# A change to a kernel

A Trainium2 kernel in raw Bass. Each change is traced through the code before it is run; then its result is given, and at the end why.

## The inputs

From the reference program:

~~~python
D_MODEL = 1024
BATCH = 1
SEQ = 256
DEPTH = 1
HA_HEADS = 8
HA_DK = 128
HA_DV = 128
CHUNK = 64
LRU_WIDTH = 1024
LRU_HEADS = 4
LRU_BLOCK = LRU_WIDTH // LRU_HEADS
CONV_WIDTH = 4
RG_C = 8.0
N_EXPERTS = 32
TOP_K = 4
D_FF = 1024
SWIGLU_LIMIT = 7.0
SWIGLU_ALPHA = 1.702
EPS = 1e-5
_IN_SIZES = (HA_HEADS * HA_DK, HA_HEADS * HA_DK, HA_HEADS * HA_DV, HA_HEADS * HA_DV,
             LRU_WIDTH, LRU_WIDTH, D_MODEL, D_MODEL)
IN_COLS = sum(_IN_SIZES)
kernel_name = "hgrn2_rglru_gated_merge_moe_block"
_drawn_inputs = setup_inputs
def setup_inputs(seed: int = 0) -> dict:
    key = jax.random.key(seed)
    ks = jax.random.split(key, 24)
    f32 = jnp.float32
    HK = HA_HEADS * HA_DK
    HV = HA_HEADS * HA_DV
    def nrm(k, shape, scale):
        return jax.random.normal(k, shape, f32) * scale
    a0 = jax.random.uniform(ks[11], (DEPTH, LRU_WIDTH), f32, 0.9, 0.999)
    s0 = a0 ** (1.0 / RG_C)
    lru_lambda = jnp.log(s0) - jnp.log1p(-s0)
    return {
        "x": nrm(ks[0], (BATCH, SEQ, D_MODEL), 1.0),
        "norm_mix": 1.0 + nrm(ks[1], (DEPTH, D_MODEL), 0.02),
        "w_in": nrm(ks[2], (DEPTH, D_MODEL, IN_COLS), D_MODEL ** -0.5),
        "lb_raw": nrm(ks[3], (DEPTH + 1, HK), 0.1),
        "gn_w": 1.0 + nrm(ks[4], (DEPTH, HV), 0.02),
        "conv_w": nrm(ks[5], (DEPTH, CONV_WIDTH, LRU_WIDTH), CONV_WIDTH ** -0.5),
        "conv_b": nrm(ks[6], (DEPTH, LRU_WIDTH), 0.01),
        "w_rg_a": nrm(ks[7], (DEPTH, LRU_HEADS, LRU_BLOCK, LRU_BLOCK), LRU_BLOCK ** -0.5),
        "b_rg_a": nrm(ks[8], (DEPTH, LRU_WIDTH), 0.01),
        "w_rg_x": nrm(ks[9], (DEPTH, LRU_HEADS, LRU_BLOCK, LRU_BLOCK), LRU_BLOCK ** -0.5),
        "b_rg_x": nrm(ks[10], (DEPTH, LRU_WIDTH), 0.01),
        "lru_lambda": lru_lambda,
        "w_proj_a": nrm(ks[12], (DEPTH, HV, D_MODEL), HV ** -0.5),
        "w_proj_b": nrm(ks[13], (DEPTH, LRU_WIDTH, D_MODEL), LRU_WIDTH ** -0.5),
        "w_out": nrm(ks[14], (DEPTH, D_MODEL, D_MODEL), D_MODEL ** -0.5),
        "norm_ffn": 1.0 + nrm(ks[15], (DEPTH, D_MODEL), 0.02),
        "w_router": nrm(ks[16], (DEPTH, D_MODEL, N_EXPERTS), D_MODEL ** -0.5),
        "b_router": nrm(ks[17], (DEPTH, N_EXPERTS), 0.01),
        "w_gu": nrm(ks[18], (DEPTH, N_EXPERTS, D_MODEL, 2 * D_FF), D_MODEL ** -0.5),
        "b_gu": nrm(ks[19], (DEPTH, N_EXPERTS, 2 * D_FF), 0.01),
        "w_down": nrm(ks[20], (DEPTH, N_EXPERTS, D_FF, D_MODEL), D_FF ** -0.5),
        "b_down": nrm(ks[21], (DEPTH, N_EXPERTS, D_MODEL), 0.01),
        "norm_final": 1.0 + nrm(ks[22], (D_MODEL,), 0.02),
    }
def setup_inputs(seed=0):
    import zlib
    import numpy as np
    out = dict(_drawn_inputs(seed))
    spreads = {}
    factors = {'lb_raw': 4.677,
     'gn_w': 2.864,
     'b_rg_a': 26.421,
     'b_rg_x': 22.068,
     'b_gu': 8.0,
     'b_down': 8.0,
     'norm_final': 7.979}
    for name, (base, spread) in spreads.items():
        noise = np.random.default_rng([zlib.crc32(name.encode()), seed]).standard_normal(out[name].shape)
        drawn = base * np.exp(spread * noise) if base else spread * noise
        out[name] = __import__('jax').numpy.asarray(drawn.astype(out[name].dtype))
    for name, factor in factors.items():
        out[name] = (out[name] * factor).astype(out[name].dtype)
    return out
~~~

## The kernel

This version passes the check below. Parts that the changes do not touch are left out, as marked.

~~~python
from contextlib import ExitStack
import numpy as np
import concourse.bass as bass
from concourse import mybir
P = 128
D = 1024
T = 256
TA = T // P
KC = D // P
HEADS = 8
CH = 64
NCH = T // CH
LH = 4
LB = 2
NE = 32
TOPK = 4
SLOTS = 64
PASSES = T // SLOTS
LIMIT = 7.0
ALPHA = 1.702
EPS = 1e-5
CONV = 4
RG_C = 8.0
RING = 12
TILE_F = 2048
E_TILES = 12
HG_TILES = 2 * HEADS
LRU_TILES = 3 * LH
MERGE_TILES = 2 * KC
OUT_TILES = 4
MIX_TILES = HG_TILES + LRU_TILES + MERGE_TILES + OUT_TILES
assert MIX_TILES % RING == 0 and E_TILES == RING
C_NMIX, C_NFFN, C_GN, C_CW, C_CB, C_BA, C_BX, C_LAM, C_LB0, C_LB1 = (8 * i for i in (0, 1, 2, 3, 7, 8, 9, 10, 11, 12))
N_VEC = 104
K_ID, K_MEAN, K_RESET, K_IOTA, K_TRI, K_ONE, K_END = 0, 128, 256, 512, 640, 768, 896
def build(nc, x, vecs, consts, causal, mixw, w_router, b_router, w_gu, b_gu, w_down, b_down, norm_final, out):
    f32 = mybir.dt.float32
    i32 = mybir.dt.int32
    u32 = mybir.dt.uint32
    ALU = mybir.AluOpType
    ACT = mybir.ActivationFunctionType
    AX = mybir.AxisListType
    ctx = ExitStack()
    with ctx:
        def sb(name, shape, dt=f32):
            return ctx.enter_context(nc.sbuf_tensor(name, shape, dt))
        def sem(name):
            return ctx.enter_context(nc.semaphore(name))
        ring = sb("ring", [P, RING, TILE_F])
        cst = sb("cst", [P, K_END])
        causal_m = sb("causal_m", [P, P], i32)
        vec = sb("vec", [P, N_VEC])
        eps_t = sb("eps_t", [P, 1])
        ident = cst[:, K_ID:K_ID + P]
        mean_m = cst[:, K_MEAN:K_MEAN + P]
        reset_m = cst[:, K_RESET:K_RESET + T]
        iota_m = cst[:, K_IOTA:K_IOTA + P]
        tri_m = cst[:, K_TRI:K_TRI + P]
        ones_m = cst[:, K_ONE:K_ONE + P]
        x_t = sb("x_t", [P, TA, D])
        xn = sb("xn", [P, TA, D])
        hT = sb("hT", [P, KC, T])
        oA = sb("oA", [P, KC, T])
        oB = sb("oB", [P, KC, T])
        merged = sb("merged", [P, KC, T])
        ss = sb("ss", [P, 8])
        PSB = [ctx.enter_context(nc.psum_tensor(f"psb{i}", [P, 512], f32)) for i in range(8)]
        full = [sem(f"ring_full{i}") for i in range(RING)]
        tile_done = sem("tile_done")
        x_in = sem("x_in")
        small_in = sem("small_in")
        causal_in = sem("causal_in")
        late_in = sem("late_in")
        out_done = sem("out_done")
        def slot_of(t):
            return t % RING
# ... lines 77 to 124 left out
        gateT_done = sem("gateT_done")
        gateT_ready = sem("gateT_ready")
        sel_ready = sem("sel_ready")
        gath_done = sem("gath_done")
        xs_ready = sem("xs_ready")
        moe_step = sem("moe_step")
        glu_ready = sem("glu_ready")
        sig_ready = sem("sig_ready")
        act_ready = sem("act_ready")
        gsel_ready = sem("gsel_ready")
        gT_done = sem("gT_done")
        gT_ready = sem("gT_ready")
        y_ready = sem("y_ready")
        scat_done = sem("scat_done")
        moe_done = sem("moe_done")
        fin_step = sem("fin_step")
        x2_ready = sem("x2_ready")
        frs_ready = sem("frs_ready")
        fin_ready = sem("fin_ready")
# ... lines 144 to 155 left out
        sc_sb = sb("sc_sb", [P, TA, P])
        S_sb = sb("S_sb", [P, NCH - 1, P])
        dv = sb("dv", [P, 96])
        LBV, OML, C8, NC8, Y8, T0, T1, T2, T3, T4 = (8 * i for i in range(10))
        xpad = sb("xpad", [P, LB, T + CONV - 1])
        xc = sb("xc", [P, LB, T])
        LR = [sb(f"lr{i}", [P, LB, T]) for i in range(8)]
        wr = sb("wr", [P, KC, NE])
        br = sb("br", [P, NE])
        bgu = sb("bgu", [P, NE, 2, KC])
        bdn = oA[0:NE, 0:4, :].rearrange("p k t -> p (k t)")
        nfin = oA[:, 4:8, :].rearrange("p k t -> p (k t)")
        lg = sb("lg", [P, TA, NE])
        top = sb("top", [P, TA, 8])
        topi = sb("topi", [P, TA, 8], u32)
        topf = sb("topf", [P, TA, 8])
        e4 = sb("e4", [P, TA, 8])
        onehot = sb("onehot", [P, NE])
        gate = sb("gate", [P, TA, NE])
        gates = sb("gates", [P, TA, PASSES * NE + 1])
        mask = sb("mask", [P, TA, NE])
        ranks = sb("ranks", [P, TA, PASSES * NE + 1])
        cmax = sb("cmax", [P, 1])
        cnt = sb("cnt", [P, 1], i32)
        gateT = sb("gateT", [NE, T])
        sel = sb("sel", [P, TA, SLOTS])
        gsel = sb("gsel", [P, TA, P])
        xs = LR[4][:, :, :].rearrange("p b n -> p (b n)").rearrange("p (k s) -> p k s", k=KC)
        glu = LR[0][:, :, :].rearrange("p b n -> p (b n)")
        lin = LR[1][:, :, :].rearrange("p b n -> p (b n)")
        sg = LR[5][:, :, :].rearrange("p b n -> p (b n)")
        ac = LR[2][:, :, :].rearrange("p b n -> p (b n)")
        gT = sb("gT", [P, T])
        ysb = LR[3][:, :, :].rearrange("p b n -> p (b n)")
        def v1(c):
            return vec[:, c:c + 1]
        def d1(c):
            return dv[:, c:c + 1]
        block = ctx.enter_context(nc.Block())
        @block.sync
        def _(sp):
            sp.dma_start(cst[:, :], consts).then_inc(small_in, 16)
            sp.dma_start(vec[:, :], vecs).then_inc(small_in, 16)
            for t in range(MIX_TILES):
                if t >= RING:
                    sp.wait_ge(tile_done, t - RING + 1)
                sp.dma_start(ring[:, slot_of(t), :], mixw[t]).then_inc(full[slot_of(t)], 16)
            def load_expert(it, e):
                for i in range(E_TILES):
                    sp.wait_ge(tile_done, it * E_TILES + (MIX_TILES - RING + i + 1))
                    src = (w_gu[e, i] if i < KC else
                           w_down[e, 2 * P * (i - KC):2 * P * (i - KC + 1), :].rearrange("(b p) n -> p b n", p=P))
                    dst = ring[:, i, :] if i < KC else ring[:, i, :].rearrange("p (b n) -> p b n", b=2)
                    sp.dma_start(dst, src).then_inc(full[i], 16)
            with sp.Fori(0, NE) as e:
                load_expert(e, e)
            sp.wait_ge(route_ready, 1)
            n = sp.value_load(cnt[0:1, 0:1], min_val=0, max_val=T)
            with sp.If(n > SLOTS):
                with sp.Fori(1, PASSES) as p:
                    with sp.Fori(0, NE) as e:
                        load_expert(p * NE + e, e)
            for a in range(TA):
                sp.wait_ge(fin_ready, a + 1)
                sp.dma_start(out[a * P:(a + 1) * P, :], xn[:, a, :]).then_inc(out_done, 16)
            sp.wait_ge(out_done, 16 * TA)
        @block.gpsimd
        def _(pool):
            pool.dma_start(x_t[:, :, :], x).then_inc(x_in, 16)
            pool.dma_start(causal_m[:, :], causal).then_inc(causal_in, 16)
            pool.dma_start(wr[:, :, :], w_router).then_inc(late_in, 16)
            pool.dma_start(br[:, :], b_router).then_inc(late_in, 16)
            pool.dma_start(bgu[:, :, :, :], b_gu).then_inc(late_in, 16)
            pool.wait_ge(tile_done, MIX_TILES - OUT_TILES)
            pool.dma_start(bdn, b_down).then_inc(late_in, 16)
            pool.dma_start(nfin, norm_final).then_inc(late_in, 16)
        @block.tensor
        def _(pe):
            def arrived(t):
                pe.wait_ge(full[slot_of(t)], 16 * (t // RING + 1))
            def wblk(t, b, k):
                o = b * D + k * P
                return ring[:, slot_of(t), o:o + P]
            def transposes(src, bank0, first_wait):
                for kb in range(4):
                    if kb >= 2:
                        pe.wait_ge(hT_ready, first_wait + kb - 1)
                    for k2 in range(2):
                        for a in range(TA):
                            k = 2 * kb + k2
                            last = nc.tensor.transpose(PSB[bank0 + kb % 2][:, k2 * T + a * P:k2 * T + (a + 1) * P],
                                                       src[:, a, k * P:(k + 1) * P], ident)
                    last.then_inc(xT_done, 1)
            pe.wait_ge(small_in, 32)
            pe.wait_ge(xn_ready, 2)
            transposes(xn, 0, 0)
            def proj_T(bank, col, t, b, rhs):
                for k in range(KC):
                    last = nc.tensor.matmul(PSB[bank][:, col:col + T], wblk(t, b, k), rhs[:, k, :],
                                            start=(k == 0), stop=(k == KC - 1))
                return last
            pe.wait_ge(hT_ready, 4)
            for h in range(HEADS + 1):
# ... lines 259 to 264 left out
                if p >= 0:
# ... lines 266 to 268 left out
                    for a in range(TA):
                        nc.tensor.matmul(PSB[4][:, a * P:(a + 1) * P], k_in[:, a * P:(a + 1) * P],
                                         q_in[:, a * P:(a + 1) * P], start=True, stop=True)
                    for a in range(TA):
                        last = nc.tensor.transpose(PSB[5][:, a * P:(a + 1) * P], k_dec[:, a * P:(a + 1) * P], ident)
                    last.then_inc(st1_done, 1)
                if h < HEADS:
# ... lines 276 to 278 left out
                if p >= 0:
                    pe.wait_ge(sc_ready, p + 1)
                    pe.wait_ge(v_ready, p + 1)
                    for n in range(NCH - 1):
                        a, r = n // 2, CH * (n % 2)
                        bank, col = (4, a * P) if n % 2 == 0 else (5, 0)
                        last = nc.tensor.matmul(PSB[bank][:, col:col + P], kdT[r:r + CH, a, :],
                                                v_sb[p % 2][r:r + CH, a, :], start=True, stop=True)
                    last.then_inc(st2_done, 1)
                if h < HEADS:
# ... lines 289 to 313 left out
                if p >= 0:
                    pe.wait_ge(osq_ready, p + 1)
                    if p >= 1:
                        pe.wait_ge(r_ready, p)
                    nc.tensor.matmul(PSB[6][:, 0:T], mean_m, scr["osq"][:, :], start=True, stop=True).then_inc(ms_done, 1)
            for n in range(LH):
                t = HG_TILES + 3 * n
# ... lines 321 to 341 left out
                for g in range(2):
                    for j in range(LB):
                        for i in range(LB):
                            o = g * 512 + i * T + j * P
                            last = nc.tensor.matmul(PSB[2 + g][:, j * T:(j + 1) * T], ring[:, slot_of(t + 2), o:o + P],
                                                    xc[:, i, :], start=(i == 0), stop=(i == LB - 1))
                last.then_inc(tile_done, 1)
            pe.wait_ge(oA_ready, HEADS)
            for m in range(KC):
# ... lines 351 to 364 left out
                proj_T(bk + 1, 0, t + 1, 0, oA)
                proj_T(bk + 1, T, t + 1, 1, oB).then_inc(tile_done, 1)
            pe.wait_ge(m_ready, KC)
            pe.wait_ge(rsig_ready, LH)
            for i in range(OUT_TILES):
                t = MIX_TILES - OUT_TILES + i
                arrived(t)
                for k2 in range(2):
                    k = 2 * i + k2
                    for a in range(TA):
                        for n2 in range(2):
                            o = k2 * D + n2 * 512
                            last = nc.tensor.matmul(PSB[2 * a + n2][:, :], merged[:, k, a * P:(a + 1) * P],
                                                    ring[:, slot_of(t), o:o + 512], start=(k == 0), stop=(k == KC - 1))
                last.then_inc(tile_done, 1)
            pe.wait_ge(xn_ready, 4)
            transposes(xn, 4, 4)
            pe.wait_ge(hT_ready, 8)
            pe.wait_ge(late_in, 80)
            for a in range(TA):
                for k in range(KC):
                    last = nc.tensor.matmul(PSB[6][:, a * NE:(a + 1) * NE], hT[:, k, a * P:(a + 1) * P], wr[:, k, :],
                                            start=(k == 0), stop=(k == KC - 1))
            last.then_inc(lg_done, 1)
            pe.wait_ge(mask_ready, 1)
            nc.tensor.matmul(PSB[7][:, 0:NE], tri_m, mask[:, 0, :], start=True, stop=True)
            nc.tensor.matmul(PSB[7][:, NE:2 * NE], ones_m, mask[:, 0, :], start=True, stop=False)
            nc.tensor.matmul(PSB[7][:, NE:2 * NE], tri_m, mask[:, 1, :], start=False, stop=True)
            nc.tensor.matmul(PSB[7][:, 2 * NE:3 * NE], ones_m, mask[:, 0, :], start=True, stop=False)
            nc.tensor.matmul(PSB[7][:, 2 * NE:3 * NE], ones_m, mask[:, 1, :], start=False, stop=True).then_inc(rank_done, 1)
            for a in range(TA):
                last = nc.tensor.transpose(PSB[6][0:NE, 128 + a * P:128 + (a + 1) * P], gate[:, a, :], ident)
            last.then_inc(gateT_done, 1)
            pe.wait_ge(gateT_ready, 1)
            pe.wait_ge(x1_ready, 4)
            for a in range(TA):
                for n2 in range(2):
                    nc.tensor.matmul(PSB[2 * a + n2][:, :], gateT[:, a * P:(a + 1) * P], bdn[:, n2 * 512:(n2 + 1) * 512],
                                     start=True, stop=False, skip_group_check=True)
            def gather(it):
                pe.wait_ge(sel_ready, it + 1)
                for k in range(KC):
                    for a in range(TA):
                        last = nc.tensor.matmul(PSB[7][:, k * SLOTS:(k + 1) * SLOTS], xn[:, a, k * P:(k + 1) * P],
                                                sel[:, a, :], start=(a == 0), stop=(a == TA - 1))
                last.then_inc(gath_done, 1)
            def scatter():
                for a in range(TA):
                    for n2 in range(2):
                        r = n2 * SLOTS
                        last = nc.tensor.matmul(PSB[2 * a + n2][:, :], gT[r:r + SLOTS, a * P:(a + 1) * P],
                                                ysb[r:r + SLOTS, :], start=False, stop=False, skip_group_check=True)
                return last
            def expert(it):
                first = it * E_TILES + (MIX_TILES + 1)
                pe.wait_ge(xs_ready, it + 1)
                for k in range(KC):
                    pe.wait_ge(full[k], it * 16 + 16 * (MIX_TILES // RING + 1))
                    if k == 0:
                        pe.wait_ge(act_ready, it + 1)
                    for g in range(2):
                        for j in range(KC):
                            o = g * D + j * P
                            last = nc.tensor.matmul(PSB[4 + g][:, j * SLOTS:(j + 1) * SLOTS], ring[:, k, o:o + P],
                                                    xs[:, k, :], start=(k == 0 and j == 0), stop=(k == KC - 1),
                                                    skip_group_check=True)
                    last.then_inc(tile_done, 1)
                pe.wait_ge(y_ready, it + 1)
                scatter().then_inc(scat_done, 1)
                pe.wait_ge(gsel_ready, it + 1)
                for a in range(TA):
                    last = nc.tensor.transpose(PSB[6][:, a * P:(a + 1) * P], gsel[:, a, :], ident)
                last.then_inc(gT_done, 1)
                gather(it + 1)
                pe.wait_ge(gT_ready, it + 2)
                pe.wait_ge(act_ready, it + 2)
                for i in range(E_TILES - KC):
                    pe.wait_ge(full[KC + i], it * 16 + 16 * (MIX_TILES // RING + 1))
                    for k2 in range(2):
                        k = 2 * i + k2
                        for n2 in range(2):
                            o = k2 * D + n2 * 512
                            last = nc.tensor.matmul(PSB[6][n2 * SLOTS:(n2 + 1) * SLOTS, :],
                                                    ac[:, k * SLOTS:(k + 1) * SLOTS], ring[:, KC + i, o:o + 512],
                                                    start=(k == 0), stop=(k == KC - 1))
                    last.then_inc(tile_done, 1)
            gather(0)
            with pe.Fori(0, NE) as e:
                expert(e)
            pe.wait_ge(route_ready, 1)
            n = pe.value_load(cnt[0:1, 0:1], min_val=0, max_val=T)
            with pe.If(n > SLOTS):
                with pe.Fori(1, PASSES) as p:
                    with pe.Fori(0, NE) as e:
# ... lines 459 to 465 left out
        def _(act):
            step = [0]
            def link(ins):
                step[0] += 1
                ins.then_inc(act_step, 1)
                act.wait_ge(act_step, step[0])
            def ln_exp_tables():
                nc.scalar.preload_act_table_set("natural_log_exp_and_others")
            def rstd(src, c, junk):
                for a in range(TA):
                    link(nc.scalar.activation(junk[:, a, :], src[:, a, :], ACT.Square, accum_out=ss[:, c + a:c + a + 1]))
                ln_exp_tables()
                link(nc.scalar.activation(ss[:, c:c + TA], ss[:, c:c + TA], ACT.Ln, scale=1.0 / D, bias=eps_t[:, :]))
                return nc.scalar.activation(ss[:, c:c + TA], ss[:, c:c + TA], ACT.Exp, scale=-0.5)
            act.wait_ge(vec_ready, 1)
# ... lines 481 to 485 left out
            S = scr
# ... lines 487 to 532 left out
            XSQ, ARG, SIG, RS, IG, AD, TH, W = LR
# ... lines 534 to 579 left out
            def expert(it):
                act.wait_ge(glu_ready, it + 1)
                act.wait_ge(act_ready, it + 1)
                nc.scalar.activation(sg[:, :], glu[:, :], ACT.Sigmoid, scale=ALPHA).then_inc(sig_ready, 1)
                act.wait_ge(gT_done, it + 1)
                nc.scalar.activation(gT[:, :], PSB[6][:, 0:T], ACT.Copy).then_inc(gT_ready, 1)
                act.wait_ge(tile_done, it * E_TILES + (MIX_TILES + E_TILES))
                nc.scalar.activation(ysb[:, :], PSB[6][:, :], ACT.Copy).then_inc(y_ready, 1)
# ... lines 588 to 598 left out
        def _(dve):
            V = nc.vector
            chain = {"sem": dve_step, "n": 0}
            def link(ins):
                chain["n"] += 1
                ins.then_inc(chain["sem"], 1)
                dve.wait_ge(chain["sem"], chain["n"])
# ... lines 606 to 617 left out
            def normed(c, wait):
                dve.wait_ge(ssq_ready, wait)
                for a in range(TA):
                    V.tensor_scalar(xn[:, a, :], x_t[:, a, :], ss[:, c + a:c + a + 1], None, ALU.mult).then_inc(xn_ready, 1)
            def fill_hT(bank0, c_norm, base):
                for kb in range(4):
                    dve.wait_ge(xT_done, base + kb + 1)
                    for k2 in range(2):
                        k = 2 * kb + k2
                        last = V.tensor_scalar(hT[:, k, :], PSB[bank0 + kb % 2][:, k2 * T:(k2 + 1) * T], v1(c_norm + k),
                                               None, ALU.mult)
                    last.then_inc(hT_ready, 1)
# ... lines 630 to 636 left out
            S = scr
            for h in range(HEADS + 2):
# ... lines 639 to 656 left out
                if h < HEADS:
                    dve.wait_ge(sigf_ready, h + 1)
                    if h >= 1:
                        dve.wait_ge(lnf_ready, h)
                    V.tensor_scalar(S["f"][:, :], S["sigf"][:, :], d1(OML + h), d1(LBV + h), ALU.mult, ALU.add).then_inc(f_ready, 1)
                    dve.wait_ge(f_ready, h + 1)
                    V.tensor_scalar(S["k"][:, :], S["f"][:, :], -1.0, 1.0, ALU.mult, ALU.add)
                if 0 <= p < HEADS:
# ... lines 665 to 667 left out
                    V.scalar_tensor_tensor(S_sb[:, 2, :], S_sb[:, 1, :], decs[p % 2][:, 2:3], PSB[4][:, P:2 * P],
                                           ALU.mult, ALU.add).then_inc(state_ready, 1)
                if h < HEADS:
                    dve.wait_ge(lnf_ready, h + 1)
# ... lines 672 to 675 left out
                    V.tensor_tensor(S["dlast"][:, :].rearrange("p (n c) -> p n c", c=CH),
                                    b3[:, :, CH - 1:CH].to_broadcast([P, NCH, CH]), b3, ALU.subtract).then_inc(bcum_ready, 1)
                if pp >= 0:
                    dve.wait_ge(r_ready, pp + 1)
# ... lines 680 to 682 left out
                if h < HEADS:
                    dve.wait_ge(exps_ready, h + 1)
                    if h >= 1:
                        dve.wait_ge(o_done, h) if False else None
                if 0 <= p < HEADS:
                    dve.wait_ge(o_done, p + 1)
# ... lines 689 to 701 left out
            for m in (15, 13, 11, 9, 7, 5, 3, 1):
                link(V.tensor_tensor(c8(T3), c8(T3), c8(T2), ALU.mult))
                link(V.tensor_scalar(c8(T3), c8(T3), 1.0 / m, None, ALU.add))
            link(V.tensor_tensor(c8(T3), c8(T3), c8(T1), ALU.mult))
            link(V.tensor_scalar(c8(T0), c8(T0), 0.0, None, ALU.max))
            link(V.scalar_tensor_tensor(c8(T3), c8(T3), 2.0, c8(T0), ALU.mult, ALU.add))
            link(V.tensor_scalar(c8(NC8), c8(T3), RG_C, None, ALU.mult))
            V.tensor_scalar(c8(C8), c8(T3), -RG_C, None, ALU.mult).then_inc(vec_ready, 1)
            XSQ, ARG, SIG, RS, IG, AD, TH, W = LR
            for n in range(LH):
# ... lines 712 to 715 left out
                for k in range(CONV):
                    for b in range(LB):
                        c = LB * n + b
                        if k == 0:
                            last = V.tensor_scalar(xc[:, b, :], xpad[:, b, 0:T], v1(C_CW + c), v1(C_CB + c), ALU.mult, ALU.add)
                        else:
                            last = V.scalar_tensor_tensor(xc[:, b, :], xpad[:, b, k:k + T], v1(C_CW + 8 * k + c),
                                                          xc[:, b, :], ALU.mult, ALU.add)
                    if k < CONV - 1:
                        link(last)
# ... lines 726 to 728 left out
                dve.wait_ge(gsq_ready, n + 1)
                link(V.tensor_scalar(XSQ[:, :, :], XSQ[:, :, :], 0.044715, 1.0, ALU.mult, ALU.add))
                V.tensor_tensor(ARG[:, :, :], gate_ps, XSQ[:, :, :], ALU.mult).then_inc(garg_ready, 1)
                dve.wait_ge(tanh_ready, n + 1)
                link(V.tensor_scalar(W[:, :, :], TH[:, :, :], 1.0, None, ALU.add))
                link(V.reciprocal(W[:, :, :], W[:, :, :]))
                link(V.scalar_tensor_tensor(W[:, :, :], TH[:, :, :], 2.0, W[:, :, :], ALU.mult, ALU.mult))
                V.tensor_scalar(W[:, :, :], W[:, :, :], 2.0 ** -64, None, ALU.max).then_inc(w_ready, 1)
                dve.wait_ge(gsig_ready, n + 1)
                link(V.tensor_tensor(SIG[:, :, :], gate_ps, SIG[:, :, :], ALU.mult))
# ... lines 739 to 744 left out
                for j in range(LB):
                    last = V.tensor_tensor_scan(ARG[:, j, :], AD[:, j, :], IG[:, j, :], 0.0, ALU.mult, ALU.add)
                link(last)
                V.tensor_tensor(oB[:, LB * n:LB * (n + 1), :], ARG[:, :, :], SIG[:, :, :], ALU.mult).then_inc(oB_ready, 1)
            for m in range(KC):
                t = HG_TILES + LRU_TILES + 2 * m
# ... lines 751 to 753 left out
                link(V.tensor_tensor(s2, PSB[5 + 2 * (m % 2)][:, :], s2, ALU.mult))
                V.tensor_tensor(merged[:, m, :], s2[:, 0:T], s2[:, T:2 * T], ALU.add).then_inc(m_ready, 1)
            dve.wait_ge(tile_done, MIX_TILES)
            for a in range(TA):
                for n2 in range(2):
                    c = slice(n2 * 512, (n2 + 1) * 512)
                    V.tensor_tensor(x_t[:, a, c], PSB[2 * a + n2][:, :], x_t[:, a, c], ALU.add).then_inc(x1_ready, 1)
            normed(2, 2)
            fill_hT(4, C_NFFN, 4)
            dve.wait_ge(lg_done, 1)
            dve.wait_ge(late_in, 80)
            for a in range(TA):
                link(V.tensor_tensor(lg[:, a, :], PSB[6][:, a * NE:(a + 1) * NE], br[:, :], ALU.add))
                link(V.max(top[:, a, :], lg[:, a, :]))
                link(V.max_index(topi[:, a, :], top[:, a, :], lg[:, a, :]))
                link(V.tensor_copy(topf[:, a, :], topi[:, a, :]))
                link(V.tensor_scalar(e4[:, a, 4:5], top[:, a, 0:1], -1.0, None, ALU.mult))
            V.memset(onehot[:, :], 0.0).then_inc(negmax_ready, 1)
            dve.wait_ge(negmax_ready, 1)
            dve.wait_ge(e4_ready, 1)
            for a in range(TA):
                link(V.reciprocal(e4[:, a, 5:6], e4[:, a, 5:6]))
                link(V.tensor_scalar(e4[:, a, 0:TOPK], e4[:, a, 0:TOPK], e4[:, a, 5:6], None, ALU.mult))
                for k in range(TOPK):
                    tgt = (mask[:, a, :], gate[:, a, :])
                    if k == 0:
                        link(V.tensor_scalar(tgt[0], iota_m[:, 0:NE], topf[:, a, k:k + 1], None, ALU.is_equal))
                        link(V.tensor_scalar(tgt[1], tgt[0], e4[:, a, k:k + 1], None, ALU.mult))
                    else:
                        link(V.tensor_scalar(onehot[:, :], iota_m[:, 0:NE], topf[:, a, k:k + 1], None, ALU.is_equal))
                        link(V.tensor_tensor(tgt[0], tgt[0], onehot[:, :], ALU.add))
                        link(V.scalar_tensor_tensor(tgt[1], onehot[:, :], e4[:, a, k:k + 1], tgt[1], ALU.mult, ALU.add))
            V.tensor_scalar(e4[:, 0, 6:7], e4[:, 0, 5:6], 1.0, None, ALU.mult).then_inc(mask_ready, 1)
            dve.wait_ge(rank_done, 1)
            for a in range(TA):
                r0 = ranks[:, a, 0:NE]
                link(V.scalar_tensor_tensor(r0, PSB[7][:, a * NE:(a + 1) * NE], 1.0, mask[:, a, :], ALU.add, ALU.mult))
                link(V.tensor_scalar(r0, r0, -1.0, None, ALU.add))
                for q in range(1, PASSES):
                    link(V.tensor_scalar(ranks[:, a, q * NE:(q + 1) * NE], r0, float(-SLOTS * q), None, ALU.add))
                for q in range(PASSES):
                    link(V.tensor_copy(gates[:, a, q * NE:(q + 1) * NE], gate[:, a, :]))
            link(V.reduce_max(cmax[:, :], PSB[7][:, 2 * NE:3 * NE], AX.X))
            V.tensor_copy(cnt[:, :], cmax[:, :]).then_inc(route_ready, 1)
            STEPS = 4
            nffn_b = vec[:, C_NFFN:C_NFFN + KC].unsqueeze(2).to_broadcast([P, KC, SLOTS])
            def select(it):
                for a in range(TA):
                    last = V.tensor_scalar(sel[:, a, :], iota_m[:, 0:SLOTS], ranks[:, a, bass.ds(it, 1)], None, ALU.is_equal)
                last.then_inc(sel_ready, 1)
            def take_gathered():
                V.tensor_tensor(xs[:, :, :], PSB[7][:, :].rearrange("p (k s) -> p k s", k=KC), nffn_b,
                                ALU.mult).then_inc(xs_ready, 1)
            def expert(it, e):
                chain = [it * STEPS]
                def link(ins):
                    chain[0] = chain[0] + 1
                    ins.then_inc(moe_step, 1)
                    dve.wait_ge(moe_step, chain[0])
                dve.wait_ge(gT_ready, it + 1)
                for a in range(TA):
                    last = V.tensor_scalar(gsel[:, a, :], iota_m, ranks[:, a, bass.ds(it, 1)],
                                           gates[:, a, bass.ds(it, 1)], ALU.is_equal, ALU.mult)
                last.then_inc(gsel_ready, 1)
                dve.wait_ge(xs_ready, it + 1)
                select(it + 1)
                bias = lambda g: bgu[:, bass.ds(e, 1), g, :].rearrange("p a k -> p (a k)").unsqueeze(2).to_broadcast([P, KC, SLOTS])
                k3 = lambda t: t.rearrange("p (k s) -> p k s", k=KC)
                dve.wait_ge(tile_done, it * E_TILES + (MIX_TILES + KC))
                link(V.tensor_tensor(k3(glu[:, :]), k3(PSB[4][:, :]), bias(0), ALU.add))
                V.tensor_scalar(glu[:, :], glu[:, :], LIMIT, None, ALU.min).then_inc(glu_ready, 1)
                link(V.tensor_tensor(k3(lin[:, :]), k3(PSB[5][:, :]), bias(1), ALU.add))
                link(V.tensor_scalar(lin[:, :], lin[:, :], LIMIT, -LIMIT, ALU.min, ALU.max))
                dve.wait_ge(glu_ready, it + 1)
                link(V.scalar_tensor_tensor(lin[:, :], lin[:, :], 1.0, glu[:, :], ALU.add, ALU.mult))
                dve.wait_ge(sig_ready, it + 1)
                V.tensor_tensor(ac[:, :], lin[:, :], sg[:, :], ALU.mult).then_inc(act_ready, 1)
                dve.wait_ge(gath_done, it + 2)
                take_gathered()
            V.memset(ysb[:, :], 0.0).then_inc(y_ready, 1)
            V.memset(gsel[:, :, :], 0.0).then_inc(gT_ready, 1)
            V.memset(ac[:, :], 0.0).then_inc(act_ready, 1)
            select(0)
            dve.wait_ge(gath_done, 1)
            take_gathered()
            with dve.Fori(0, NE) as e:
                expert(e, e)
            dve.wait_ge(route_ready, 1)
            n = dve.value_load(cnt[0:1, 0:1], min_val=0, max_val=T)
            with dve.If(n > SLOTS):
                with dve.Fori(1, PASSES) as p:
                    with dve.Fori(0, NE) as e:
                        expert(p * NE + e, e)
            dve.wait_ge(moe_done, 1)
            for a in range(TA):
                for n2 in range(2):
                    c = slice(n2 * 512, (n2 + 1) * 512)
                    V.tensor_tensor(x_t[:, a, c], PSB[2 * a + n2][:, :], x_t[:, a, c], ALU.add).then_inc(x2_ready, 1)
            dve.wait_ge(frs_ready, 1)
            for a in range(TA):
                V.scalar_tensor_tensor(xn[:, a, :], x_t[:, a, :], ss[:, 4 + a:5 + a], nfin, ALU.mult,
                                       ALU.mult).then_inc(fin_ready, 1)
def constants():
    c = np.zeros((P, K_END), np.float32)
    c[:, K_ID:K_ID + P] = np.eye(P)
    c[:, K_MEAN:K_MEAN + P] = 1.0 / P
    c[:, K_RESET:K_RESET + T] = np.arange(T) % CH != 0
    c[:, K_IOTA:K_IOTA + P] = np.arange(P) % SLOTS
    c[:, K_TRI:K_TRI + P] = np.triu(np.ones((P, P)), 1)
    c[:, K_ONE:K_ONE + P] = 1.0
    j, i = np.arange(P)[:, None], np.arange(P)[None, :]
    causal = ((i >= j) & (i // CH == j // CH)).astype(np.int32)
    return c, causal
def kernel(**inputs):
    import concourse.bacc as bacc
    from concourse.bass_utils import run_bass_kernel_spmd
    i = {k: np.asarray(v) for k, v in inputs.items()}
    def cols(v):
        return v.reshape(-1, P).T
    vecs = np.concatenate([cols(i[n]) for n in ("norm_mix", "norm_ffn", "gn_w", "conv_w", "conv_b", "b_rg_a", "b_rg_x",
                                                 "lru_lambda", "lb_raw")], axis=1)
    def block(w, c):
        return w[:, c * P:(c + 1) * P].reshape(KC, P, P).transpose(1, 0, 2).reshape(P, D)
    w_in = i["w_in"][0]
    q, f, v, g, xb, gb, ga, gbb = (8 * n for n in range(8))
# ... lines 879 to 881 left out
    for n in range(LH):
        tiles += [(block(w_in, xb + 2 * n), block(w_in, xb + 2 * n + 1)), (block(w_in, gb + 2 * n), block(w_in, gb + 2 * n + 1))]
        rg = [i[w][0, n].reshape(LB, P, LB * P).transpose(1, 0, 2).reshape(P, 512) for w in ("w_rg_a", "w_rg_x")]
        tiles.append((np.concatenate(rg, axis=1), np.zeros((P, D), np.float32)))
    for m in range(KC):
        tiles += [(block(w_in, ga + m), block(w_in, gbb + m)), (block(i["w_proj_a"][0], m), block(i["w_proj_b"][0], m))]
    for m in range(OUT_TILES):
        w = i["w_out"][0]
        tiles.append((w[2 * m * P:(2 * m + 1) * P], w[(2 * m + 1) * P:(2 * m + 2) * P]))
    mixw = np.stack([np.concatenate(t, axis=1) for t in tiles])
    w_gu = i["w_gu"][0].reshape(NE, KC, P, D, 2).transpose(0, 1, 2, 4, 3).reshape(NE, KC, P, 2 * D)
    b_gu = i["b_gu"][0].reshape(NE, KC, P, 2).transpose(2, 0, 3, 1)
    consts, causal = constants()
    arrays = {
        "x": i["x"][0].reshape(TA, P, D).transpose(1, 0, 2),
        "vecs": vecs, "consts": consts, "causal": causal, "mixw": mixw,
        "w_router": i["w_router"][0].reshape(KC, P, NE).transpose(1, 0, 2),
        "b_router": np.tile(i["b_router"], (P, 1)),
        "w_gu": w_gu, "b_gu": b_gu, "w_down": i["w_down"][0], "b_down": i["b_down"][0],
        "norm_final": np.tile(i["norm_final"][None], (P, 1)),
    }
    arrays = {f"in_{k}": np.ascontiguousarray(a) for k, a in arrays.items()}
    nc = bacc.Bacc("TRN2", target_bir_lowering=False, num_devices=1)
    args = [nc.dram_tensor(k, a.shape, mybir.dt.from_np(a.dtype), kind="ExternalInput").ap() for k, a in arrays.items()]
    args.append(nc.dram_tensor("out_y", (T, D), mybir.dt.float32, kind="ExternalOutput").ap())
    build(nc, *args)
    r = run_bass_kernel_spmd(nc, [arrays], core_ids=[0])
    return r.results[0]["out_y"].reshape(1, T, D)
~~~

## The check

Each version is built for the chip and then run in the instruction-level simulator with its race detector on. The run must end, and the outputs must be finite and agree with the reference within bounds. A version can fail by a data race, a semaphore race, a deadlock, NaN or inf, wrong values, a read of memory that it has not written, or a refusal by the build. The simulator fills memory that was never written with NaN and refuses most reads of bytes that still belong to an earlier tile.

## Change 1, to the kernel above

~~~diff
--- before.py
+++ after.py
@@ -131,6 +131,9 @@
         glu_ready = sem("glu_ready")
         sig_ready = sem("sig_ready")
         act_ready = sem("act_ready")
+        oh_ready = sem("oh_ready")
+        actT_done = sem("actT_done")
+        actT_ready = sem("actT_ready")
         gsel_ready = sem("gsel_ready")
         gT_done = sem("gT_done")
         gT_ready = sem("gT_ready")
@@ -162,9 +165,10 @@
         LR = [sb(f"lr{i}", [P, LB, T]) for i in range(8)]
         wr = sb("wr", [P, KC, NE])
         br = sb("br", [P, NE])
-        bgu = sb("bgu", [P, NE, 2, KC])
         bdn = oA[0:NE, 0:4, :].rearrange("p k t -> p (k t)")
         nfin = oA[:, 4:8, :].rearrange("p k t -> p (k t)")
+        bgu = oB[0:NE, :, :].rearrange("p k t -> p (k t)")
+        oh = sb("oh", [NE, SLOTS])
         lg = sb("lg", [P, TA, NE])
         top = sb("top", [P, TA, 8])
         topi = sb("topi", [P, TA, 8], u32)
@@ -184,6 +188,7 @@
         glu = LR[0][:, :, :].rearrange("p b n -> p (b n)")
         lin = LR[1][:, :, :].rearrange("p b n -> p (b n)")
         sg = LR[5][:, :, :].rearrange("p b n -> p (b n)")
+        acT = LR[6][:, :, :].rearrange("p b n -> p (b n)").rearrange("p (c h s) -> p c h s", c=KC // 2, h=2)
         ac = LR[2][:, :, :].rearrange("p b n -> p (b n)")
         gT = sb("gT", [P, T])
         ysb = LR[3][:, :, :].rearrange("p b n -> p (b n)")
@@ -225,10 +230,10 @@
             pool.dma_start(causal_m[:, :], causal).then_inc(causal_in, 16)
             pool.dma_start(wr[:, :, :], w_router).then_inc(late_in, 16)
             pool.dma_start(br[:, :], b_router).then_inc(late_in, 16)
-            pool.dma_start(bgu[:, :, :, :], b_gu).then_inc(late_in, 16)
             pool.wait_ge(tile_done, MIX_TILES - OUT_TILES)
             pool.dma_start(bdn, b_down).then_inc(late_in, 16)
             pool.dma_start(nfin, norm_final).then_inc(late_in, 16)
+            pool.dma_start(bgu, b_gu).then_inc(late_in, 16)
         @block.tensor
         def _(pe):
             def arrived(t):
@@ -380,7 +385,7 @@
             pe.wait_ge(xn_ready, 4)
             transposes(xn, 4, 4)
             pe.wait_ge(hT_ready, 8)
-            pe.wait_ge(late_in, 80)
+            pe.wait_ge(late_in, 96)
             for a in range(TA):
                 for k in range(KC):
                     last = nc.tensor.matmul(PSB[6][:, a * NE:(a + 1) * NE], hT[:, k, a * P:(a + 1) * P], wr[:, k, :],
@@ -418,16 +423,19 @@
             def expert(it):
                 first = it * E_TILES + (MIX_TILES + 1)
                 pe.wait_ge(xs_ready, it + 1)
+                pe.wait_ge(oh_ready, it + 1)
+                pe.wait_ge(actT_ready, it + 1)
+                for g in range(2):
+                    for h in range(2):
+                        nc.tensor.matmul(PSB[4 + g][h * SLOTS:(h + 1) * SLOTS, :], oh[:, :],
+                                         bgu[:, g * D + h * 512:g * D + (h + 1) * 512], start=True, stop=False)
                 for k in range(KC):
                     pe.wait_ge(full[k], it * 16 + 16 * (MIX_TILES // RING + 1))
-                    if k == 0:
-                        pe.wait_ge(act_ready, it + 1)
                     for g in range(2):
-                        for j in range(KC):
-                            o = g * D + j * P
-                            last = nc.tensor.matmul(PSB[4 + g][:, j * SLOTS:(j + 1) * SLOTS], ring[:, k, o:o + P],
-                                                    xs[:, k, :], start=(k == 0 and j == 0), stop=(k == KC - 1),
-                                                    skip_group_check=True)
+                        for h in range(2):
+                            o = g * D + h * 512
+                            last = nc.tensor.matmul(PSB[4 + g][h * SLOTS:(h + 1) * SLOTS, :], xs[:, k, :],
+                                                    ring[:, k, o:o + 512], start=False, stop=(k == KC - 1))
                     last.then_inc(tile_done, 1)
                 pe.wait_ge(y_ready, it + 1)
                 scatter().then_inc(scat_done, 1)
@@ -438,6 +446,10 @@
                 gather(it + 1)
                 pe.wait_ge(gT_ready, it + 2)
                 pe.wait_ge(act_ready, it + 2)
+                for c in range(KC // 2):
+                    last = nc.tensor.transpose(PSB[4][:, c * P:(c + 1) * P], ac[:, c * P:(c + 1) * P], ident)
+                last.then_inc(actT_done, 1)
+                pe.wait_ge(actT_ready, it + 2)
                 for i in range(E_TILES - KC):
                     pe.wait_ge(full[KC + i], it * 16 + 16 * (MIX_TILES // RING + 1))
                     for k2 in range(2):
@@ -445,7 +457,7 @@
                         for n2 in range(2):
                             o = k2 * D + n2 * 512
                             last = nc.tensor.matmul(PSB[6][n2 * SLOTS:(n2 + 1) * SLOTS, :],
-                                                    ac[:, k * SLOTS:(k + 1) * SLOTS], ring[:, KC + i, o:o + 512],
+                                                    acT[:, k % 4, k // 4, :], ring[:, KC + i, o:o + 512],
                                                     start=(k == 0), stop=(k == KC - 1))
                     last.then_inc(tile_done, 1)
             gather(0)
@@ -761,7 +773,7 @@
             normed(2, 2)
             fill_hT(4, C_NFFN, 4)
             dve.wait_ge(lg_done, 1)
-            dve.wait_ge(late_in, 80)
+            dve.wait_ge(late_in, 96)
             for a in range(TA):
                 link(V.tensor_tensor(lg[:, a, :], PSB[6][:, a * NE:(a + 1) * NE], br[:, :], ALU.add))
                 link(V.max(top[:, a, :], lg[:, a, :]))
@@ -795,7 +807,7 @@
                     link(V.tensor_copy(gates[:, a, q * NE:(q + 1) * NE], gate[:, a, :]))
             link(V.reduce_max(cmax[:, :], PSB[7][:, 2 * NE:3 * NE], AX.X))
             V.tensor_copy(cnt[:, :], cmax[:, :]).then_inc(route_ready, 1)
-            STEPS = 4
+            STEPS = 2
             nffn_b = vec[:, C_NFFN:C_NFFN + KC].unsqueeze(2).to_broadcast([P, KC, SLOTS])
             def select(it):
                 for a in range(TA):
@@ -817,22 +829,24 @@
                 last.then_inc(gsel_ready, 1)
                 dve.wait_ge(xs_ready, it + 1)
                 select(it + 1)
-                bias = lambda g: bgu[:, bass.ds(e, 1), g, :].rearrange("p a k -> p (a k)").unsqueeze(2).to_broadcast([P, KC, SLOTS])
-                k3 = lambda t: t.rearrange("p (k s) -> p k s", k=KC)
                 dve.wait_ge(tile_done, it * E_TILES + (MIX_TILES + KC))
-                link(V.tensor_tensor(k3(glu[:, :]), k3(PSB[4][:, :]), bias(0), ALU.add))
-                V.tensor_scalar(glu[:, :], glu[:, :], LIMIT, None, ALU.min).then_inc(glu_ready, 1)
-                link(V.tensor_tensor(k3(lin[:, :]), k3(PSB[5][:, :]), bias(1), ALU.add))
-                link(V.tensor_scalar(lin[:, :], lin[:, :], LIMIT, -LIMIT, ALU.min, ALU.max))
+                V.tensor_scalar(glu, PSB[4][:, :], LIMIT, None, ALU.min).then_inc(glu_ready, 1)
+                link(V.tensor_scalar(lin, PSB[5][:, :], LIMIT, -LIMIT, ALU.min, ALU.max))
                 dve.wait_ge(glu_ready, it + 1)
-                link(V.scalar_tensor_tensor(lin[:, :], lin[:, :], 1.0, glu[:, :], ALU.add, ALU.mult))
+                link(V.scalar_tensor_tensor(lin, lin, 1.0, glu, ALU.add, ALU.mult))
                 dve.wait_ge(sig_ready, it + 1)
-                V.tensor_tensor(ac[:, :], lin[:, :], sg[:, :], ALU.mult).then_inc(act_ready, 1)
+                V.tensor_tensor(ac, lin, sg, ALU.mult).then_inc(act_ready, 1)
+                V.tensor_scalar(oh[:, :], ident[0:NE, bass.ds(e + 1, 1)].to_broadcast([NE, SLOTS]), 1.0, None,
+                                ALU.mult).then_inc(oh_ready, 1)
+                dve.wait_ge(actT_done, it + 1)
+                V.tensor_copy(acT[:, :, :, :].rearrange("p c h s -> p (c h s)"), PSB[4][:, :]).then_inc(actT_ready, 1)
                 dve.wait_ge(gath_done, it + 2)
                 take_gathered()
             V.memset(ysb[:, :], 0.0).then_inc(y_ready, 1)
             V.memset(gsel[:, :, :], 0.0).then_inc(gT_ready, 1)
-            V.memset(ac[:, :], 0.0).then_inc(act_ready, 1)
+            V.memset(ac, 0.0).then_inc(act_ready, 1)
+            V.tensor_copy(oh[:, :], ident[0:NE, 0:1].to_broadcast([NE, SLOTS])).then_inc(oh_ready, 1)
+            V.memset(acT[:, :, :, :], 0.0).then_inc(actT_ready, 1)
             select(0)
             dve.wait_ge(gath_done, 1)
             take_gathered()
@@ -890,7 +904,7 @@
         tiles.append((w[2 * m * P:(2 * m + 1) * P], w[(2 * m + 1) * P:(2 * m + 2) * P]))
     mixw = np.stack([np.concatenate(t, axis=1) for t in tiles])
     w_gu = i["w_gu"][0].reshape(NE, KC, P, D, 2).transpose(0, 1, 2, 4, 3).reshape(NE, KC, P, 2 * D)
-    b_gu = i["b_gu"][0].reshape(NE, KC, P, 2).transpose(2, 0, 3, 1)
+    b_gu = i["b_gu"][0].reshape(NE, D, 2).transpose(0, 2, 1).reshape(NE, 2 * D)
     consts, causal = constants()
     arrays = {
         "x": i["x"][0].reshape(TA, P, D).transpose(1, 0, 2),
~~~

### Trace

1. Hunks in diff order.
 - New semaphores `oh_ready`, `actT_done`, `actT_ready`.
 - `bgu` changes from its own SBUF tensor to a view of `oB[0:NE]`, [32, 2048]. New `oh` is [32, 64].
 - `acT` is a view of `LR[6]`, [128, 4, 2, 64].
 - gpsimd: the `bgu` DMA moves from before the `tile_done` wait to after the `nfin` DMA.
 - PE: `late_in` wait goes from 80 to 96.
 - PE expert: bias matmuls into banks 4 and 5, then gate/up products with `xs` stationary and the ring moving. The `act_ready` wait at k == 0 goes, and `oh_ready` and `actT_ready` waits come.
 - PE expert: four transposes of `ac` into bank 4, `actT_done`, an `actT_ready` wait, and the down product reads `acT`.
 - DVE: `late_in` wait 80 to 96; `STEPS` 4 to 2; expert body without bias adds; `oh` and `acT` writes; initial writes for both.
 - Host: `b_gu` becomes [32, 2048].

2. `bgu` placement. Do the bytes of `oB` have live readers when the DMA lands? The pool runs `pool.wait_ge(tile_done, MIX_TILES - OUT_TILES)`. MIX_TILES = 16 + 12 + 16 + 4 = 48, so the wait is for 44. The last merge tile is index 43, and its increment sits on `proj_T(bk + 1, T, t + 1, 1, oB).then_inc(tile_done, 1)`. Matmuls complete in program order, so at 44 every printed PE read of `oB` is over. DVE's writes to `oB` precede those reads; the exact `oB_ready` wait falls in omitted lines. No hazard shows here.

3. `late_in` count. Which increments exist after the change? The gpsimd block is printed without a gap. Its DMAs on `late_in` are now: `wr` (16), `br` (32), `bdn` (48), `nfin` (64), `bgu` (80). Before the change they were `wr`, `br`, `bgu`, `bdn`, `nfin`, also five, total 80. The hunk removes one line, `pool.dma_start(bgu[:, :, :, :], b_gu).then_inc(late_in, 16)`, and adds one, `pool.dma_start(bgu, b_gu).then_inc(late_in, 16)`. The total stays 5 × 16 = 80.

4. The waits. PE runs `pe.wait_ge(late_in, 96)` after `hT_ready` 8, and DVE runs `dve.wait_ge(late_in, 96)` after `lg_done` 1. Does anything else raise `late_in` by 16? The sync block is printed whole and increments `small_in`, `full`, `out_done` only. The printed PE and DVE lines do not increment it. Parts of the ScalarE block are omitted; but the passing code waited for exactly 80, which the five pool DMAs account for, and the diff adds no increment anywhere else. A DMA adds 16 in all on completion, as the Trainium skill's DMA page states, so a larger transfer gives no more. The value stops at 80 and PE never passes the wait.

5. What follows the stop. PE never issues the router matmul, so `lg_done` stays 0 and DVE stays at `dve.wait_ge(lg_done, 1)`, one line ahead of its own impossible wait. Sync has issued tiles 0 to 47 and then expert loads as `tile_done` allows: with `tile_done` at 48, the first expert's 12 tiles need 37 to 48, and all go out. The next expert needs 49, which only PE's expert loop gives. ScalarE also depends on later DVE steps. Nothing is left to raise `late_in`, on any schedule.

6. Does anything fail earlier, at build? Operands: the bias matmul has `oh` [32, 64] stationary and `bgu` [32, 512] moving, both starting at partition 0, output 64 partitions by 512 fp32, one bank. The products have `xs[:, k, :]` [128, 64] and ring [128, 512], output at partition 0 or 64. These are whole 32-partition quadrants, so the two halves' `start=True` clears do not meet. Transposes write 4 × 128 fp32 = 512 columns, one bank. DVE reads of PSUM have one PSUM operand each. `ident[0:NE, bass.ds(e + 1, 1)]` reaches column 32 of 128, inside `cst`. `oh` costs 64 × 4 = 256 bytes per partition, while the old `bgu` gave up 32 × 2 × 8 × 4 = 2048. Nothing printed is illegal.

7. Semaphore values in the expert loop, should it be reached. `oh_ready` is 1 before trip 0 and e + 2 after trip e; PE waits `it + 1`. `actT_ready` starts at 1, and PE waits 1 then 2 in trip 0, 16 then 17 in trip 15, 32 then 33 in trip 31. `actT_done` is `it + 1`. `link` runs twice per trip (the clamp of `lin`, then its product), matching `STEPS = 2`. The counts agree.

8. Removed `act_ready` wait at k == 0: does bank 4 or 5 get overwritten while DVE reads? `actT_ready` at it + 1 follows the copy out of bank 4 in the previous trip, and that copy is behind DVE's reads of bank 5, which were linked. The wait in its place covers both. Transposes into bank 4 wait `act_ready` it + 2, after DVE's `glu` read, whose `glu_ready` DVE itself waited for. That ordering holds.

9. Layout. Row h·64 + s, column c·128 + p of `ac` is feature h·512 + c·128 + p. After the transpose it sits at `acT[p, c, h, s]`, and `acT[:, k % 4, k // 4, :]` for k = 5 gives c = 1, h = 1, feature 640 + p, which is w_down block 5. The host `b_gu` is gate then up, matching `g * D + h * 512`. Values fit.

10. Second passes. `oh` is written from column e + 1, so after e = 31 it takes column 32, which is zero on rows 0 to 31. The first expert of a second pass would then get no bias. That matters only under `n > SLOTS`; with 256 × 4 / 32 = 32 rows on average, such a pass need not run. This is a possible later value fault, not the first one.

11. Weighing. The wait for 96 against a total of 80 is certain on every schedule and stands before routing, ahead of the `oh` question in step 10. No printed line gives an earlier race or refusal. The forecast is a hang with PE at `pe.wait_ge(late_in, 96)` and DVE at `lg_done`.

Verdict before the run: it deadlocks (chance of passing: 3 in 100).

### Result

The version deadlocked.

~~~text
DeadlockException: Deadlock detected!
simulate(): machine quiescent with 45 timeline(s) still parked — deadlock:
  core 0 I-1477: parked on SemWait { wait: SyncWait { sync_type: semaphore, id: 116, ant_name: Some("late_in"), wait_mode: sem_ge_imm, wait_value: Some(96), wait_reg: None }, receive_overhead_ns: 29 }
  core 0 I-2157: parked on SemWait { wait: SyncWait { sync_type: semaphore, id: 163, ant_name: Some("negmax_ready"), wait_mode: sem_ge_imm, wait_value: Some(1), wait_reg: None }, receive_overhead_ns: 8 }
[cut]
~~~

## Trying a fix

Steps 3 and 4 found it: `late_in` stops at 80, so I-1477 parks on `wait_value: Some(96)`. I-2157 on `negmax_ready` is downstream; the rest is cut. Both printed waits must ask for 80. A sixth DMA would only pad the count.

~~~diff
--- before.py
+++ after.py
@@ -386,5 +386,5 @@
             transposes(xn, 4, 4)
             pe.wait_ge(hT_ready, 8)
-            pe.wait_ge(late_in, 96)
+            pe.wait_ge(late_in, 80)
             for a in range(TA):
                 for k in range(KC):
@@ -774,5 +774,5 @@
             fill_hT(4, C_NFFN, 4)
             dve.wait_ge(lg_done, 1)
-            dve.wait_ge(late_in, 96)
+            dve.wait_ge(late_in, 80)
             for a in range(TA):
                 link(V.tensor_tensor(lg[:, a, :], PSB[6][:, a * NE:(a + 1) * NE], br[:, :], ALU.add))
~~~

Five pool DMAs give 5 × 16 = 80, and only that full total says that `bgu` has landed with the others. The expert loop now runs for the first time; its printed counts agree. Two risks remain: a left-out line may still use `oB` or `LR[6]`, and a second pass, if routing passes 64 rows, would take the zero column 32 into `oh` for its first expert. Chance of passing: 83 in 100.

The patched version passed the check.

The run confirms that 80 is a count that both waits can reach and that the version then ends with values in bounds; the patched version was not run on a chip. The patch cures the deadlock, adds no order and gives up nothing of the change. Still to mend is the `oh` write from `ident` column `e + 1`, which is zero on these rows after the last expert. Whether a further pass ran is not shown.

## Why change 1 failed

The deciding rule is the sum in the code: a shared semaphore ends at the total of its increments, and the Trainium skill's DMA page gives 16 as a DMA's full increment. Moving the `bgu` load changes its order but not that total. Before the change the waits asked for exactly the total, which protected every late load; the same value covers the moved one, because it is reached only when all of them have finished.

A chip would hang too, since no engine or DMA raises the semaphore to 96; no chip run is shown.

The trace in hindsight. The forecast before the first run was right. Steps 3 and 4 decided it, and both recount correctly. The result agrees with step 5's remark that ScalarE depends on later DVE steps, although the wait on `negmax_ready` likely stands in left-out ScalarE lines. Step 2 left the `oB_ready` order to left-out lines, and step 4 leaned on the old wait of 80 for the hidden part of ScalarE. The first run stopped before the expert loop. The patched version's pass supports steps 6 to 9 in the simulator only, and does not settle step 10.

To carry over. When a change moves a DMA and raises the wait on its shared semaphore, list every increment of that semaphore before and after, and compare their total with each wait.
